# A change to a kernel

A Trainium2 kernel in raw Bass. Each change is traced through the code before it is run; then its result is given, and at the end why.

## The inputs

From the reference program:

~~~python
D_MODEL = 1024
BATCH = 1
SEQ = 512
DEPTH = 2
N_A_LAYERS = DEPTH // 2
N_B_LAYERS = DEPTH - N_A_LAYERS
HEAD_DIM = 64
SB_HEADS = D_MODEL // HEAD_DIM
NSA_HEADS = D_MODEL // HEAD_DIM
NSA_KV_GROUPS = 4
NSA_HPG = NSA_HEADS // NSA_KV_GROUPS
CMP_LEN = 32
CMP_STRIDE = 16
CMP_HIDDEN = 256
SEL_LEN = 64
SEL_TOPK = 16
WINDOW = 512
D_FF = 4 * D_MODEL
ROPE_THETA = 500000.0
ROT_DIM = HEAD_DIM // 4
Q_BLOCK = 128
NORM_EPS = 1e-5
NEG = -1e30
FORCED_SCORE = 1e6
DEPTH_2 = 1
MIX_WIDTH = D_MODEL
SWA_Q_HEADS = 8
SWA_KV_HEADS = 2
SWA_GROUP = SWA_Q_HEADS // SWA_KV_HEADS
WINDOW_2 = 128
BLOCK = 128
DIFF_HEADS = 4
DIFF_VDIM = 2 * HEAD_DIM
SWA_Q_COLS = SWA_Q_HEADS * HEAD_DIM
SWA_KV_COLS = SWA_KV_HEADS * HEAD_DIM
DIFF_QK_COLS = DIFF_HEADS * 2 * HEAD_DIM
DIFF_V_COLS = DIFF_HEADS * DIFF_VDIM
IN_COLS = SWA_Q_COLS + 2 * SWA_KV_COLS + 2 * DIFF_QK_COLS + DIFF_V_COLS
SWA_OUT = SWA_Q_HEADS * HEAD_DIM
DIFF_OUT = DIFF_HEADS * DIFF_VDIM
MEM_LEN = 256
CROSS_HEADS = 4
def setup_inputs(seed=0):
    out = dict(first_inputs(seed))
    for name, value in second_inputs(seed + 1).items():
        if name != "x":
            out[name + "_2"] = value
    return out
def setup_inputs(seed=0):
    import zlib
    import numpy as np
    out = dict(_drawn_inputs(seed))
    spreads = {}
    factors = {'kv_norm': 8.0,
     'nsa_gate_b': 4.53,
     'g_mix_2': 4.641,
     'sinks_2': 8.0,
     'lambda_q1_2': 6.379,
     'lambda_k1_2': 4.569,
     'lambda_k2_2': 4.039,
     'g_diff_2': 5.433,
     'g_cross_2': 8.0,
     'g_mem_2': 8.0,
     'g_mlp_2': 10.011,
     'g_final_2': 8.33}
    for name, (base, spread) in spreads.items():
        noise = np.random.default_rng([zlib.crc32(name.encode()), seed]).standard_normal(out[name].shape)
        drawn = base * np.exp(spread * noise) if base else spread * noise
        out[name] = __import__('jax').numpy.asarray(drawn.astype(out[name].dtype))
    for name, factor in factors.items():
        out[name] = (out[name] * factor).astype(out[name].dtype)
    return out
~~~

## The kernel

This version passes the check below. Parts that the changes do not touch are left out, as marked.

~~~python
import concourse.bass as bass
from concourse import mybir
from concourse.alu_op_type import AluOpType as ALU
from contextlib import ExitStack
import numpy as np
F32 = mybir.dt.float32
F32R = mybir.dt.float32r
I32 = mybir.dt.int32
ACT = mybir.ActivationFunctionType
AXL = mybir.AxisListType
P = 128
S = 512
# ... lines 13 to 16 left out
HD = 64
# ... lines 18 to 20 left out
NCP = 32
EPS = 1e-5
NEG = -1e30
BIG = 3e38
TWO_PI = 6.283185307179586
TP1 = 6.28125
TP2 = float(np.float32(np.round((TWO_PI - TP1) * 2.0 ** 20) / 2.0 ** 20))
TP3 = float(np.float32(TWO_PI - TP1 - TP2))
PI_SAFE = 3.1415925
MAGIC = 12582912.0
LAM_INIT = 0.2
STAGES = [("sb_qkv", 12), ("sb_o", 4), ("mlp0", 32), ("kv", 15), ("nsa_o", 4),
          ("mlp1", 32), ("in", 9), ("out", 4), ("ckv", 8), ("cq", 4), ("co", 4), ("mlp2", 32)]
FIRST = {}
NBLK = 0
for _name, _n in STAGES:
    FIRST[_name] = NBLK
    NBLK += _n
KEYS = FIRST["kv"]
VALUES = (KEYS + 4, KEYS + 6)
SQUEEZE = ((KEYS + 5, KEYS + 7), (KEYS + 10, KEYS + 12))
GATE = KEYS + 8
QUERIES = (KEYS + 9, KEYS + 11, KEYS + 13, KEYS + 14)
GAINED = [KEYS, KEYS + 1, KEYS + 2, KEYS + 3, VALUES[0], VALUES[1], GATE, *QUERIES]
GAINS = ["mix0", "mlp0", "kv", "mix1", "mlp1", "final1", "mix2", "mem", "cross", "mlp2", "final2"]
LATE_PARTS = (((4, 6), (5, 6), (6, 6), (0, 7)), ((1, 7), (2, 7), (3, 7), (4, 7)), ((5, 7), (6, 7), (7, 6), (7, 7)))
def build_program(nc, dram, out):
    b = FIRST
    with ExitStack() as ctx:
        base = [(nc.sbuf_base + 63) // 64 * 64]
        def place(name, shape, dt=F32, at=None):
            size = 4 * int(np.prod(shape[1:]))
            size = (size + 31) // 32 * 32
            if at is None:
                at = base[0]
                base[0] += size
            return nc.alloc_sbuf_tensor_at(name, shape, dt, offset=at)
        def sem(name):
            return ctx.enter_context(nc.semaphore(name))
        KB = 1024
        x = place("x_res", [P, KT, S])
        HOFF = base[0]
        h_hi = place("h_hi", [P, KT, S], F32R)
        h_lo = place("h_lo", [P, KT, S], F32R)
        w_raw = place("w_raw", [P, 2, KT, BLK])
        w_hi = place("w_hi", [P, 2, KT, BLK], F32R)
        w_lo = place("w_lo", [P, 2, KT, BLK], F32R)
        OOFF = base[0]
        o_hi = place("o_hi", [P, KT, S], F32R)
        o_lo = place("o_lo", [P, KT, S], F32R)
        AOFF = base[0]
        base[0] += 48 * KB
        NOFF = base[0]
        nrm = place("nrm", [P, 2, S])
        rstd = place("rstd", [P, S])
# ... lines 76 to 82 stand in the diff
        stick_mask = place("stick_mask", [P, 2, 2, 5 * P], at=XOFF)
        m_causal = place("m_causal", [P, S])
        m_swa = place("m_swa", [P, 2 * P])
        m_cmp = place("m_cmp", [P, QT, NCP])
        ident = place("ident", [P, P])
        ones = place("ones", [P, P])
        cosT = place("cosT", [P, S])
        sinT = place("sinT", [P, S])
        gain = place("gain", [P, len(GAINS), KT])
        gate_b = place("gate_b", [P, 48])
        sinks = place("sinks", [P, 8])
        nsink = place("nsink", [P, 8])
        cpos = place("cpos", [P, 2, 16])
        w2c = place("w2c", [P, 2, 2, HD])
        anyv = place("anyv", [P, 4])
        invf = place("invf", [P, 1])
        gdiff = place("gdiff", [P, 1])
        neglam = place("neglam", [P, 1])
        x_max, x_bias, x_sum, x_rcp = (place("x_" + n, [P, 4, QT]) for n in ("max", "bias", "sum", "rcp"))
        n_min, n_sum, n_rcp = (place("n_" + n, [P, 4, 2, 2]) for n in ("min", "sum", "rcp"))
        eps_c = place("eps_c", [P, 2])
        rcol = place("rcol", [P, QT])
        gain12 = place("gain12", [P, KT])
        hid_buf = place("hid_buf", [P, 2, S], at=NOFF)
        lamw = place("lamw", [P, 4, HD], at=AOFF + 32 * KB)
        lams = place("lams", [P, 8], at=AOFF + 34 * KB)
        lamp = place("lamp", [P, HD], at=AOFF + 35 * KB)
        assert base[0] <= nc.sbuf_usable_end, (base[0], nc.sbuf_usable_end)
        sb_qk = place("sb_qk", [P, 16, S], at=AOFF)
        v_sb = place("v_sb", [P, QT, 2 * S], at=AOFF + 32 * KB)
        step_raw = place("step_raw", [P, KT, S], at=OOFF + 16 * KB)
        left = place("left", [P, 3, 2, 5 * P], at=HOFF)
        leftT = place("leftT", [P, 2, 2, 5 * P], at=HOFF + 15 * KB)
        scaled_rows = place("scaled_rows", [P, 2, S], at=NOFF)
        tok_raw = place("tok_raw", [P, 4, 4, BLK], at=AOFF)
        tok_lo = place("tok_lo", [P, 4, 4, BLK], F32R, at=AOFF)
        tok_hi = place("tok_hi", [P, 4, 4, BLK], F32R, at=AOFF + 16 * KB)
        sum_raw = place("sum_raw", [P, 4, 4, P], at=AOFF + 32 * KB)
        sum_lo = place("sum_lo", [P, 4, 4, P], F32R, at=AOFF + 32 * KB)
        sum_hi = place("sum_hi", [P, 4, 4, P], F32R, at=AOFF + 40 * KB)
        warm = place("warm", [P, S], F32R, at=AOFF)
        first_product = place("first_product", [P, BLK], at=XOFF)
        sq2 = place("sq2", [P, S], at=XOFF + 2 * KB)
        e_cmp = place("e_cmp", [P, 2, 4, S], at=AOFF)
        kv_nat = place("kv_nat", [P, 8, S], at=AOFF + 16 * KB)
        b_raw = place("b_raw", [P, 16, 4, NCMP], at=AOFF + 40 * KB)
        k_slc = place("k_slc", [P, 4, S], at=AOFF + 32 * KB)
        k_win = place("k_win", [P, 4, S], at=AOFF + 40 * KB)
        q_plain = place("q_plain", [P, KT, S], at=AOFF)
        q_rot = place("q_rot", [P, KT, S], at=AOFF + 16 * KB)
        n_probs = place("n_probs", [P, 4, 2, 5 * P], at=HOFF)
        n_early = place("n_early", [P, 2, 2, 5 * P], at=OOFF + 6 * KB + 1024)
        n_probsT = place("n_probsT", [P, 2, 2, 5 * P], at=HOFF + 20 * KB)
# ... lines 136 to 141 stand in the diff
        turned_near = place("turned_near", [P, 2, S], at=NOFF)
        turned_far = place("turned_far", [P, 6, S], at=OOFF + 20 * KB)
        turned_keys = place("turned_keys", [P, 4, S], at=AOFF + 8 * KB)
        angle = place("angle", [P, 2, S], at=OOFF + 26 * KB)
        rope_i = place("rope_i", [P, S], I32, at=OOFF + 30 * KB)
        swapped = place("swapped", [P, 8, S], at=OOFF)
        inp = place("inp", [P, 13, S], at=AOFF)
        va = place("va", [P, QT, P], at=AOFF + 26 * KB)
        vd = place("vd", [P, QT, 512], at=AOFF + 28 * KB)
        ka_dup = place("ka_dup", [P, 2, S], at=AOFF + 36 * KB)
        od = place("od", [P, 4, S], at=AOFF + 40 * KB)
        va_T = place("va_T", [P, S], at=AOFF + 40 * KB)
        f_early = place("f_early", [P, 2, 2, 5 * P], at=OOFF + 16 * KB)
        f_probs = place("f_probs", [P, 4, 2, 5 * P], at=HOFF)
        f_probsT = place("f_probsT", [P, 2, 2, S], at=HOFF + 20 * KB)
        d_sq = place("d_sq", [P, S], at=XOFF)
        f_min, f_nm, f_sink, f_sum, f_rcp = (place("f_" + n, [P, 4, 2, 2], at=XOFF + (4 + i) * KB)
                                             for i, n in enumerate(("min", "nm", "sink", "sum", "rcp")))
        d_sum = place("d_sum", [P, 4, QT], at=XOFF + 9 * KB)
        q_hi = place("q_hi", [P, KT, S], F32R, at=AOFF)
        mk_hi = place("mk_hi", [P, KT, MEM], F32R, at=AOFF + 16 * KB)
        q_raw = place("q_raw", [P, KT, S], at=OOFF)
        q_lo = place("q_lo", [P, KT, S], F32R, at=OOFF)
        mk_raw = place("mk_raw", [P, 4, 4, MEM], at=OOFF + 16 * KB)
        mk_lo = place("mk_lo", [P, 4, 4, MEM], F32R, at=OOFF + 16 * KB)
        c_v = place("c_v", [P, 2, D], at=AOFF + 24 * KB)
        mem = place("mem_in", [P, KT, MEM], at=AOFF + 32 * KB)
        m_lo = place("m_lo", [P, KT, MEM], F32R, at=AOFF + 4 * KB)
        m_hi = place("m_hi", [P, KT, MEM], F32R, at=AOFF + 40 * KB)
        x_probs = place("x_probs", [P, 2, QT, MEM], at=AOFF + 32 * KB)
        x_probsT = place("x_probsT", [P, 2, 2, S], at=AOFF + 40 * KB)
        x_turned_hi = place("x_turned_hi", [P, 2, 2, S], F32R, at=AOFF + 40 * KB)
        x_turned_lo = place("x_turned_lo", [P, 2, 2, S], F32R, at=XOFF)
        macc = place("macc", [P, MEM], at=AOFF)
        msq = place("msq", [P, MEM], at=AOFF + 2 * KB)
        mrstd = place("mrstd", [P, MEM], at=AOFF + KB)
        ps = ctx.enter_context(nc.psum_tensor("ps", [P, 8, S], F32))
        flat = ps[:, :, :].rearrange("p a b -> p (a b)")
        raw_landed = [sem("raw_landed0"), sem("raw_landed1")]
        hi_ready, split_ready = sem("hi_ready"), sem("split_ready")
        tile_done, tile_free = sem("tile_done"), sem("tile_free")
        x_landed = [sem("x_landed%d" % i) for i in range(4)]
        w_landed = [sem("w_landed%d" % i) for i in range(3)]
        wf_hi, wf_lo, sums_landed = sem("wf_hi"), sem("wf_lo"), sem("sums_landed")
        first_landed, const_landed, mem_landed, pos_landed = sem("first_landed"), sem("const_landed"), sem("mem_landed"), sem("pos_landed")
        out_stored, shifted, dup_k, dup_a = sem("out_stored"), sem("shifted"), sem("dup_k"), sem("dup_a")
        sq_ready, acc_ready, sum_done = sem("sq_ready"), sem("acc_ready"), sem("sum_done")
        std_ready, rstd_ready = sem("std_ready"), sem("rstd_ready")
        mem_hi, mem_split, mem_squared, mem_added, final1_ready = (sem(n) for n in (
            "mem_hi", "mem_split", "mem_squared", "mem_added", "final1_ready"))
        rstd_copied, xg_ready, xp_ready = (sem(n) for n in ("rstd_copied", "xg_ready", "xp_ready"))
        hhi_ready, h_ready, xn_ready = sem("hhi_ready"), sem("h_ready"), sem("xn_ready")
        hid_y, hid_hi, hid_ready, hid_scaled = sem("hid_y"), sem("hid_hi"), sem("hid_ready"), sem("hid_scaled")
        tok_made, tok_gained, tok_high, tok_ready = sem("tok_made"), sem("tok_gained"), sem("tok_high"), sem("tok_ready")
        sums_made, sums_high, plain_high, plain_ready = sem("sums_made"), sem("sums_high"), sem("plain_high"), sem("plain_ready")
        product_done, product_copied, product_added = sem("product_done"), sem("product_copied"), sem("product_added")
        warm_ready = sem("warm_ready")
        late_done, late_free = sem("late_done"), sem("late_free")
        k_mask, k_s, k_left, k_scan, k_scaled, k_step, k_shi, k_slo, k_t, k_c, k_pv, k_hi, k_lo = (sem("k_" + n) for n in (
            "mask", "s", "left", "scan", "scaled", "step", "shi", "slo", "t", "c", "pv", "hi", "lo"))
        inputs_high, inputs_low = sem("inputs_high"), sem("inputs_low")
        c_s, c_mx, c_nm, c_p, c_rc, c_pn, c_t, c_c0, c_c1, c_pv, c_ohi, c_olo = (sem("x_" + n) for n in (
            "s", "mx", "nm", "p", "rc", "pn", "t", "c0", "c1", "pv", "ohi", "olo"))
        n_s, n_mx, n_nm, n_p, n_rc, n_pn, n_pv, n_ohi, n_olo = (sem("n_" + n) for n in (
            "s", "mx", "nm", "p", "rc", "pn", "pv", "ohi", "olo"))
# ... lines 207 to 213 stand in the diff
        trig_v, trig_a = sem("trig_v"), sem("trig_a")
        r_swapped, r_sines, r_cosines, r_turned = sem("r_swapped"), sem("r_sines"), sem("r_cosines"), sem("r_turned")
        f_s, f_mx, f_low, f_bias, f_snk, f_p, f_den, f_rc, f_scaled, f_a, f_t, f_c0, f_c1, f_pv, f_hi, f_lo = (sem("f_" + n) for n in (
            "s", "mx", "low", "bias", "snk", "p", "den", "rc", "scaled", "a", "t", "c0", "c1", "pv", "hi", "lo"))
        va_turned, va_ready = sem("va_turned"), sem("va_ready")
        d_od, d_squared, d_summed, d_log, d_rstd, d_scaled, d_turned, d_hi, d_lo = (sem("d_" + n) for n in (
            "od", "squared", "summed", "log", "rstd", "scaled", "turned", "hi", "lo"))
        def wait(eng, s, value):
            if not isinstance(value, int) or value > 0:
                eng.wait_ge(s, value)
        def f32(ap):
            return ap.bitcast(F32)
        def span(start, n):
            return bass.ds(start, n) if not isinstance(start, int) else slice(start, start + n)
        def norm(first, splits, squares, parts):
            return dict(first=first, splits=splits, squares=squares, parts=parts)
        sq, acc, acc2 = nrm[:, 0, :], nrm[:, 1, :], rstd[:, :]
        g_of = lambda name: gain[:, GAINS.index(name), :]
        x_split = lambda g: (x, S, g, h_hi, h_lo)
        NORMS = dict(
            mix0=norm(None, [x_split(g_of("mix0"))], [(x, S, None, acc)], "T"),
            mlp0=norm(b["sb_o"], [x_split(g_of("mlp0"))], [(x, S, None, acc)], "T"),
            kv=norm(b["kv"] - 4, [x_split(None)], [(x, S, None, acc)], "TN"),
            mlp1=norm(b["nsa_o"], [x_split(g_of("mlp1"))], [(x, S, None, acc)], "T"),
            mix2=norm(b["in"] - 4, [x_split(gain12)], [(x, S, None, acc), (x, S, g_of("final1"), acc2)], "double"),
            mem=norm(None, [], [], "memory"),
            cross=norm(b["out"], [x_split(g_of("cross"))], [(x, S, None, acc)], "T"),
            mlp2=norm(b["co"], [x_split(g_of("mlp2"))], [(x, S, None, acc)], "T"),
            final2=norm(NBLK - 4, [], [(x, S, None, acc)], "columns"))
        counts = [0, 0, 0]
        for i, k in enumerate(NORMS.values()):
            k.update(i=i, h0=counts[0], s0=counts[1], a0=counts[2])
            counts[0] += KT * len(k["splits"])
            counts[1] += KT * len(k["squares"])
            counts[2] += max(0, KT - 1) * len(k["squares"]) + (k["parts"] == "double") - (k["parts"] == "columns")
            k["a1"] = counts[2]
        def square_of(name, t, p):
            if name == "mix0":
                return rstd[:, :] if t % 2 == 0 else sq
            return sq2[:, :] if p else sq
        def square_free(k, name, t, p):
            if name == "mix0":
                return k["a0"] + t - 2
            return k["a0"] + len(k["squares"]) * (t - 2) + p + 1 if t > 1 else 0
        def scalar_tile(act, name, t, squares=True, splits=True, final=None):
            k = NORMS[name]
            if name == "mix0":
                act.wait_ge(x_landed[t // 2], 16)
            elif final is not None:
                act.wait_ge(*final)
            else:
                act.wait_ge(tile_free, 4 + 2 * k["first"] + t + 1)
            for src, n, g, hi, lo in k["splits"] if splits else []:
                act.activation(hi[:, t, 0:n], src[:, t, :], ACT.Copy, scale=1.0 if g is None else g[:, t:t + 1]).then_inc(hhi_ready, 1)
            m = len(k["squares"])
# ... lines 269 to 370 left out
        def tensor_idle(pe, rows, n):
            for _ in range(n):
                pe.matmul(ps[:, IDLE_BANK, :], rows[:, 0:P], rows, start=True, stop=True)
# ... lines 374 to 416 left out
        def gained_parts(blk):
# ... lines 418 to 421 left out
            return [(BLK * k, HD if blk == GATE else BLK, g[:, k:k + 1]) for k in range(KT)]
# ... lines 423 to 465 left out
        def part_of_first(c):
            return slice(2 * c, 2 * c + 2)
# ... lines 468 to 487 left out
        def tensor_first(pe):
            pe.wait_ge(tile_free, 2)
            for k in range(KT):
# ... lines 491 to 493 left out
                for j in (0, 1):
                    w = slice(j * P, j * P + P)
# ... lines 496 to 498 left out
        def tensor_block_T(pe, blk, par, r_hi, r_lo, n, ready=None, tiles=(0, 1), root=None, order=tuple(range(KT)), last=None, inner=None,
# ... lines 500 to 505 left out
            for j in tiles:
# ... lines 507 to 509 left out
                for k in order:
# ... lines 511 to 520 left out
                    w = slice(j * P, j * P + P)
# ... lines 522 to 527 left out
            for j in tiles if late else ():
                for k in behind:
                    if j == 0:
                        wait(pe, *(ready(k) if callable(ready) else (ready[0], ready[1] + ready[2] * k + 1)))
                    w = slice(j * P, j * P + P)
# ... lines 533 to 943 left out
        def tensor_sb(pe):
            def scores(k):
                p = k // 2
                for i in (0, 1):
# ... lines 948 to 950 left out
                    for e in (0, 1):
                        r = slice(HD * e, HD * e + HD)
# ... lines 953 to 964 left out
            def values(k):
# ... lines 966 to 969 left out
                for n, (j, t) in enumerate(BLOCKS[k % 2]):
                    for e in (0, 1):
                        mm = pe.matmul(ps[HD * e:HD * e + HD, 7, P * t:P * t + P], v_sb[:, j, P * p + HD * e:P * p + HD * e + HD],
# ... lines 973 to 991 left out
        def scalar_sb(act):
            def beta(k):
                wait(act, k_t, k - 2)
                for i in (0, 1):
# ... lines 996 to 998 left out
                    act.activation(left_of(k)[:, :, at:at + w], ps[:, bank:bank + 2, 0:w], ACT.Sigmoid,
                                   scale=-HD ** -0.5).then_inc(k_left, 1)
# ... lines 1001 to 1043 left out
        def pool_sb(pool):
# ... lines 1045 to 1053 left out
            for t in range(KT):
                rows, step = scaled_rows[:, t % 2, :], step_raw[:, t, :]
                pool.tensor_tensor(rows, x[:, t, :], rstd[:, :], ALU.mult).then_inc(k_scaled, 1)
                pool.wait_ge(k_scaled, t + 1)
                pool.tensor_scalar(step[:, 0:1], rows[:, 0:1], -1.0, None, ALU.mult)
                pool.tensor_tensor(step[:, 1:S], rows[:, 0:S - 1], rows[:, 1:S], ALU.subtract).then_inc(k_step, 1)
# ... lines 1060 to 1069 left out
        def tensor_cross(pe):
            def scores(h):
                wait(pe, c_p, h)
                pe.wait_ge(inputs_low, inputs_done(h, "q"))
                for t in range(QT):
                    for kc in range(2):
                        rows = slice(P * t, P * t + P)
                        mm = three(pe, ps[:, SCORE_BANK + t // 2, MEM * (t % 2):MEM * (t % 2) + MEM],
                                   q_hi[:, 2 * h + kc, rows], q_lo[:, 2 * h + kc, rows], mk_hi[:, 2 * h + kc, :], mk_lo[:, h, kc, :],
# ... lines 1079 to 1088 left out
            def values(h):
# ... lines 1090 to 1097 left out
                for mt in range(2):
                    for j in range(2):
                        if h < SPLIT_VALUES:
                            cols = slice(P * mt, P * mt + P)
# ... lines 1102 to 1262 left out
        def diff_rows(c):
            return slice(HD * c, HD * c + HD)
        def tensor_mixed(pe):
# ... lines 1266 to 1304 left out
            def values(n):
# ... lines 1306 to 1314 left out
                else:
# ... lines 1316 to 1321 left out
                    for m, (j, t) in enumerate(blocks(n)):
                        for e in (0, 1):
                            mm = pe.matmul(ps[HD * e:HD * e + HD, 6 + p % 2, P * t:P * t + P],
                                           va[:, j, HD * (p // 2):HD * (p // 2) + HD], turned[:, S * e + P * m:S * e + P * m + P],
# ... lines 1326 to 1420 left out
        def vector_mixed(dve):
            def largest(n):
                wait(dve, f_t, n - 3)
                for i in (0, 1):
# ... lines 1425 to 1428 left out
                    for e in (0, 1):
                        ins = dve.tensor_tensor_reduce(weights_of(n)[:, e, at:at + w], ps[:, bank(n, i, e), off:off + w], mask, -HD ** -0.5, BIG,
# ... lines 1431 to 1511 left out
                    each(m)
                    if m == NF + 2:
                        between(dve)
            def each(m):
                if 4 <= m < NF:
                    largest(m)
                if 4 <= m < NF + 2:
                    combine(m - 2)
                if 4 <= m < NF + 1:
                    inverse(m - 1)
                if m in (8, 10, 11):
                    sums((8, 10, 11).index(m))
                if m in (13, 14):
                    scale_diff(m - 13)
                if 3 <= m < NF + 3:
                    copy(m - 3)
                if 4 <= m < NF + 4:
                    output(m - 4)
                if NF - 2 <= m < NF:
                    low_diff(m - NF + 2)
            return first, second, rest
        def pool_mixed(pool):
            for n in range(NF):
                pool.wait_ge(f_rc, n + 1)
                if n >= ND:
                    for i in (0, 1):
                        t, at, k0, w = part(n, i)
                        both = weights_of(n)[:, :, at:at + w]
                        ins = pool.tensor_tensor(both, both, f_rcp[:, n % 4, :, i].unsqueeze(2).broadcast_to([P, 2, w]), ALU.mult)
                    ins.then_inc(f_scaled, 1)
                else:
                    for i in (0, 1):
                        t, at, k0, w = part(n, i)
                        ins = pool.tensor_scalar(weights_of(n)[:, 1, at:at + w], weights_of(n)[:, 1, at:at + w],
                                                 f_rcp[:, n % 4, 1, i:i + 1], neglam[:, 0:1], ALU.mult, ALU.mult)
                    ins.then_inc(f_scaled, 1)
                if n in (5, 7, 9):
                    h = (n - 5) // 2
                    pool.wait_ge(d_od, h + 1)
                    wait(pool, d_summed, h)
                    pool.tensor_tensor(d_sq[:, :], od[:, h, :], od[:, h, :], ALU.mult).then_inc(d_squared, 1)
        cs_max, cs_sum, cs_gate = (sem("cs_" + n) for n in ("max", "sum", "gate"))
        GROUPS = 4
        NSA = []
        for g in range(GROUPS):
            units = [(g, 2 * g + i, half, br) for i in (0, 1) for half in (0, 1) for br in (0, 1)]
            units.insert(2 if g == 0 else 0, (g, None, 0, 0))
            NSA += units
        NU = len(NSA)
        CMP_AT = [NSA.index((g, None, 0, 0)) for g in range(GROUPS)]
        TURN_AT = {4 + 3 * i: 6 + i for i in range(6)}
        EARLY_N = 2
        LAST_OF = {p: max(n for n in range(NU) if NSA[n][1] == p) for p in range(2 * GROUPS)}
        n_keys = (k_slc, k_win)
        def probs_of(n):
# ... lines 1567 to 1572 stand in the diff
            def scores(n):
                g, p, half, br = NSA[n]
                if p is None:
                    wait(pe, n_mx, 2 * n)
                    if g == 0:
                        pe.wait_ge(ccmp_done, 3)
                    for t in range(QT):
                        for i in (0, 1):
                            at = 4 * NCP * t + 2 * NCP * i
                            mm = pe.matmul(ps[:, 0, at:at + 2 * NCP], q_plain[:, 2 * g + i, P * t:P * t + P],
                                           k_cmp[:, g, :, :].rearrange("p a b -> p (a b)"), start=True, stop=True)
                    mm.then_inc(n_s, 2)
                    return
                if half + br == 0:
                    pe.wait_ge(t_turned, 5 + p)
                for i in (0, 1):
                    t, at, w = segment(half, i)
                    wait(pe, n_mx, 2 * (n - 1) + i + 1)
                    for e in (0, 1):
                        r = slice(HD * e, HD * e + HD)
                        mm = pe.matmul(ps[:, score_at(n, i, e), 0:w], q_rot[r, p, P * t:P * t + P], n_keys[br][r, g, 0:w],
                                       start=True, stop=True)
                    mm.then_inc(n_s, 1)
            def turn(n):
                g, p, half, br = NSA[n]
                pe.wait_ge(n_pn, n + 1)
                if n == 0:
                    pe.wait_ge(n_mx, 2 * EARLY_N)
                wait(pe, n_c0, n)
                wait(pe, n_c1, n_heads(n))
                if p is None:
                    for t in range(QT):
                        mm = pe.transpose(ps[:, 4, P * t:P * t + P], pcmp[:, P * t:P * t + P], ident[:, :])
                else:
                    for e in (0, 1):
                        for m, (j, t) in enumerate(BLOCKS[half]):
                            at = segment(half, TILES[half].index(t))[1] + P * j
                            c = 4 * S + P * (5 * e + m)
                            mm = pe.transpose(flat[:, c:c + P], probs_of(n)[:, e, at:at + P], ident[:, :])
                mm.then_inc(n_t, 1)
            def values(n):
                g, p, half, br = NSA[n]
                if p is None:
                    return
                rows = lambda e: slice(HD * e, HD * e + HD)
                if half + br == 0:
                    wait(pe, n_olo, p)
                pe.wait_ge(n_c0, n + 1)
                pe.wait_ge(n_c1, n_heads(n) + 1)
# ... lines 1622 to 1630 stand in the diff
                                       n_probsT[:, n % 2, e, P * m:P * m + P], start=(half + br == 0 and m == 0),
                                       stop=(half == 1 and br == 1 and m == 4))
                mm.then_inc(n_pv, 1)
            def first_scores(pe):
                pe.wait_ge(dup_k, 256)
                pe.wait_ge(g_ready, 1)
                pe.wait_ge(cgel, 5)
                scores(0)
            def rest():
                turn(0)
                scores(2)
                values(0)
                scores(3)
                for m in range(4, NU):
                    scores(m)
                    if m >= 5:
                        values(m - 4)
                    turn(m - 3)
                values(NU - 4)
                turn(NU - 3)
                pe.wait_ge(n_mx, 2 * NU)
            def second():
                values(NU - 3)
                turn(NU - 2)
            def third():
                values(NU - 2)
                turn(NU - 1)
            return first_scores, lambda: scores(1), rest, {1: second, 4: third, 7: lambda: values(NU - 1)}
        def scalar_nsa(act):
            def expo(n):
                g, p, half, br = NSA[n]
                if p is None:
                    act.wait_ge(n_nm, g + 1)
                    act.activation(pcmp[:, :], pcmp[:, :], ACT.Exp, scale=HD ** -0.5).then_inc(n_p, 1)
                    return
                act.wait_ge(n_mx, 2 * n + 2)
                for i in (0, 1):
                    t, at, w = segment(half, i)
                    for e in (0, 1):
                        ins = act.activation(probs_of(n)[:, e, at:at + w], probs_of(n)[:, e, at:at + w], ACT.Exp, scale=-1.0,
                                             bias=n_min[:, n % 4, e, i:i + 1], accum_out=n_sum[:, n % 4, e, i:i + 1])
                ins.then_inc(n_p, 1)
            def copy(n):
                g, p, half, br = NSA[n]
                act.wait_ge(n_t, n + 1)
                if p is None:
                    wait(act, n_pv, n_heads(CMP_AT[g - 1]) if g > 1 else 0)
                    act.wait_ge(t_turned, 6)
                    act.activation(cmpT[:, g % 2, :], ps[:, 4, :], ACT.Copy).then_inc(n_c0, 1)
                    return
                wait(act, n_pv, n_heads(n) - 1)
                act.activation(n_probsT[:, n % 2, :, :].rearrange("p a b -> p (a b)")[:, 0:S], ps[:, 4, :], ACT.Copy).then_inc(n_c0, 1)
            def high(n):
                p = NSA[n][1]
                if p is not None and LAST_OF[p] == n:
# ... lines 1686 to 1698 left out
        rows_of = lambda ap: ap.rearrange("p (a b) -> p a b", b=NCP)
        cmp4 = lambda ap: ap.rearrange("p (a b) -> p a b", a=QT)
        over_rows = lambda k: cstat[:, k, :].unsqueeze(2).broadcast_to([P, 16, NCP])
        def vector_nsa(dve):
            def largest(n):
                g, p, half, br = NSA[n]
                if p is None:
# ... lines 1706 to 1708 left out
                    dve.tensor_tensor(heads(pcmp[:, :]), heads(ps[:, 0, :]), m_cmp[:, :, :].unsqueeze(2).broadcast_to([P, QT, 4, NCP]),
# ... lines 1710 to 1716 left out
                for i in (0, 1):
                    t, at, w = segment(half, i)
                    dve.wait_ge(n_s, 2 * n + i + 1)
                    for e in (0, 1):
                        ins = dve.tensor_tensor_reduce(probs_of(n)[:, e, at:at + w], ps[:, score_at(n, i, e), 0:w], m_causal[:, S - w:S],
                                                       -HD ** -0.5, BIG, ALU.add, ALU.min, n_min[:, n % 4, e, i:i + 1])
# ... lines 1723 to 1847 left out
        def tensor_compress(pe, c, half):
# ... lines 1849 to 1852 left out
            for k in range(KT):
                r = slice((16 * c + 8 * half + k) * TC, (16 * c + 8 * half + k + 1) * TC)
# ... lines 1855 to 1857 left out
        def tensor_turn_hidden(pe):
# ... lines 1859 to 1861 left out
            mm.then_inc(cturned, 1)
        def tensor_compressed(pe):
            pe.wait_ge(cgel, 5)
            pe.wait_ge(tile_free, 4 + 2 * QUERIES[2] + 2)
            for rows in (slice(0, HD), slice(HD, P)):
                for m in range(2):
                    pe.matmul(ps[rows, 2, 0:TC], w2c[:, 0, m, :], cact[:, m, :], start=(m == 0), stop=(m == 1))
            for g in range(4):
                for m in range(2):
                    mm = pe.matmul(ps[:, 3, HD * g:HD * g + HD], cval[:, m, g, :, :].rearrange("p a b -> p (a b)"),
# ... lines 1872 to 1875 left out
        def pool_compress(pool):
            pool.wait_ge(tile_free, 4 + 2 * (b["kv"] + 2))
            pool.memset(k_cmp[:, :, :, :], 0.0).then_inc(half_ready, 1)
            pool.memset(e_cmp[:, :, :, S - 1:S], 0.0).then_inc(half_ready, 1)
            pool.wait_ge(half_ready, 2)
            for c in range(2):
                for g in range(4):
                    src = kv_nat[HD * (g % 2):HD * (g % 2) + HD, 2 * c + g // 2, :]
                    pool.dma_start(e_cmp[0:HD, c, g, :], src).then_inc(shifted, 16)
                    pool.dma_start(e_cmp[HD:P, c, g, 0:S - 1], src[:, 1:S]).then_inc(shifted, 16)
            pool.wait_ge(shifted, 256)
            for c in range(2):
                wait(pool, b_split, c)
                for g in range(4):
                    e = e_cmp[:, c, g, 0:16 * 32].rearrange("p (n j l) -> p j n l", j=8, l=2)
                    for half in range(2):
                        n = slice(half, half + NCMP)
                        pool.tensor_tensor(b_raw[:, 8 * half:8 * half + 8, g, :], e[:, :, n, 0],
                                           cpos[:, c, 8 * half:8 * half + 8].unsqueeze(2).broadcast_to([P, 8, NCMP]),
                                           ALU.add).then_inc(b_added, 1)
            pool.wait_ge(t_turned, 4)
            pool.wait_ge(b_split, 2)
            for dst, t0 in ((k_slc, 4), (k_win, 6)):
                for g in range(4):
                    for half in range(2):
                        pool.dma_start(dst[HD * half:HD * half + HD, g, :],
                                       kv_nat[HD * (g % 2):HD * (g % 2) + HD, t0 + g // 2, :]).then_inc(dup_k, 16)
        raw_rows = b_raw[:, :, :, :].rearrange("p a b c -> p (a b c)")
        def scalar_rows(c):
            def high(act):
                act.wait_ge(b_added, 8 * (c + 1))
                act.wait_ge(tile_done, 2 * KEYS)
                act.activation(bh[:, 16 * TC * c:16 * TC * (c + 1)], raw_rows, ACT.Copy).then_inc(b_hi, 1)
            return high
        def vector_rows(c):
            def low(dve):
                dve.wait_ge(b_hi, c + 1)
                dve.tensor_tensor(bl[:, 16 * TC * c:16 * TC * (c + 1)], raw_rows, f32(bh[:, 16 * TC * c:16 * TC * (c + 1)]),
                                  ALU.subtract).then_inc(b_split, 1)
            return low
        def vector_squeezed(dve, c):
            dve.wait_ge(tile_done, 2 * SQUEEZE[c][1] + 2)
            dve.tensor_copy(cpre[0:TC, BLK * c:BLK * c + BLK], ps[0:TC, SQUEEZE_BANK[c], 0:BLK]).then_inc(tile_free, 2)
        hu, hw, he = cpre[0:TC, :], cwork[0:TC, :], cexpb[0:TC, :]
        def vector_gelu_argument(dve):
            dve.wait_ge(tile_free, 4 + 2 * SQUEEZE[1][1] + 2)
            dve.tensor_tensor(hw, hu, hu, ALU.mult).then_inc(cgel, 1)
            dve.wait_ge(cgel, 1)
            dve.tensor_scalar(hw, hw, 0.044715, 1.0, ALU.mult, ALU.add).then_inc(cgel, 1)
            dve.wait_ge(cgel, 2)
            dve.tensor_tensor(he, hw, hu, ALU.mult).then_inc(cgel, 1)
        def scalar_gelu(act):
            act.wait_ge(cgel, 3)
            act.activation(he, he, ACT.Sigmoid, scale=2.0 * 0.7978845608028654).then_inc(cexp, 1)
            act.preload_act_table_set("exp_and_others")
        def vector_gelu(dve):
            dve.wait_ge(cexp, 1)
# ... lines 1933 to 1950 stand in the diff
                done[0] += 1
                ins.then_inc(trig_v, 1)
                dve.wait_ge(trig_v, done[0])
            ang, n = angle[:, 0, :], angle[:, 1, :]
            if table == 0:
                dve.wait_ge(pos_landed, 16)
                link(dve.tensor_copy(n, rope_i[:, :]))
                link(dve.tensor_scalar(ang, n, invf[:, 0:1], None, ALU.mult))
            for shift, add, dst in [((0.0, 0.0, sinT), (0.25, TWO_PI / 4, cosT))[table]]:
                link(dve.tensor_scalar(n, ang, 1.0 / TWO_PI, shift, ALU.mult, ALU.add))
                link(dve.tensor_scalar(n, n, MAGIC, None, ALU.add))
                link(dve.tensor_scalar(n, n, -MAGIC, None, ALU.add))
                link(dve.scalar_tensor_tensor(out=dst[:, :], in0=n, scalar=-TP1, in1=ang, op0=ALU.mult, op1=ALU.add))
                link(dve.scalar_tensor_tensor(out=dst[:, :], in0=n, scalar=-TP2, in1=dst[:, :], op0=ALU.mult, op1=ALU.add))
                link(dve.scalar_tensor_tensor(out=dst[:, :], in0=n, scalar=-TP3, in1=dst[:, :], op0=ALU.mult, op1=ALU.add))
                link(dve.tensor_scalar(dst[:, :], dst[:, :], add, PI_SAFE, ALU.add, ALU.min))
                link(dve.tensor_scalar(dst[:, :], dst[:, :], -PI_SAFE, None, ALU.max))
        def scalar_trig(act, table):
            act.wait_ge(trig_v, 10 + 8 * table)
            t = (sinT, cosT)[table]
            act.activation(t[:, :], t[:, :], ACT.Sin).then_inc(trig_a, 1)
        FIRST_CONSTS = [("eps", eps_c), ("ones", ones)]
        CONSTS = [("m_stick", m_stick), ("m_causal", m_causal), ("m_swa", m_swa), ("m_cmp", m_cmp), ("ident", ident),
                  ("cos1", cosT), ("sin1", sinT),
                  ("gate_b", gate_b), ("sinks", sinks), ("cpos", cpos), ("w2c", w2c), ("anyv", anyv), ("invf", invf),
                  ("gdiff", gdiff), ("lamw", lamw)]
        def full(t):
            return t[tuple(slice(None) for _ in t.shape)]
        def vector_consts(dve):
            dve.wait_ge(const_landed, 16 * len(CONSTS))
            for k in range(2):
                dve.tensor_tensor_reduce(lamp[:, :], lamw[:, 2 * k, :], lamw[:, 2 * k + 1, :], 1.0, 0.0, ALU.mult, ALU.add,
                                         lams[:, k:k + 1]).then_inc(lam_s, 1)
                dve.wait_ge(lam_s, k + 1)
            dve.wait_ge(lam_e, 1)
            dve.tensor_tensor(lams[:, 4:5], lams[:, 3:4], lams[:, 2:3], ALU.subtract).then_inc(lam_s, 1)
            dve.wait_ge(lam_s, 3)
            dve.tensor_scalar(neglam[:, :], lams[:, 4:5], -LAM_INIT, None, ALU.add).then_inc(lam_s, 1)
            dve.tensor_scalar(nsink[:, :], sinks[:, :], -1.0, None, ALU.mult).then_inc(lam_s, 1)
            dve.tensor_scalar(gdiff[:, :], gdiff[:, :], 1.0 - LAM_INIT, None, ALU.mult).then_inc(lam_s, 1)
            dve.tensor_tensor(gain12[:, :], g_of("final1"), g_of("mix2"), ALU.mult).then_inc(lam_s, 1)
            dve.wait_ge(lam_s, 7)
            dve.engine_nop().then_inc(consts_ready, 1)
        def scalar_consts(act):
            act.wait_ge(lam_s, 2)
            act.activation(lams[:, 2:4], lams[:, 0:2], ACT.Exp).then_inc(lam_e, 1)
        GATE_BANK = 4
        def tensor_gate_block(pe):
            par = GATE % 2
            pe.wait_ge(part_ready, GAINED.index(GATE) + 1)
            pe.wait_ge(tile_free, 2 * GATE + 1)
            for k in range(KT):
                if k == KT // 2:
                    pe.wait_ge(split_ready, GATE + 1)
                mm = three(pe, ps[0:HD, 2 * par, :], w_hi[:, par, k, 0:HD], w_lo[:, par, k, 0:HD], h_hi[:, k, :], h_lo[:, k, :],
                           k == 0, k == KT - 1)
            mm.then_inc(tile_done, 2)
        def tensor_gates(pe):
            pe.wait_ge(tile_free, 4 + 2 * GATE + 2)
            for t in range(QT):
                mm = pe.transpose(ps[:, GATE_BANK, P * t:P * t + HD], gates_T[:, P * t:P * t + P], ident[0:HD, 0:HD])
# ... lines 2012 to 2048 left out
        def _(pool):
# ... lines 2050 to 2058 left out
            for k in range(2):
                for half in range(2):
                    pool.dma_start(ka_dup[HD * half:HD * half + HD, k, :], inp[HD * k:HD * k + HD, 12, :]).then_inc(dup_a, 16)
# ... lines 2062 to 2202 left out
        def _(dve):
# ... lines 2204 to 2255 left out
            dve.tensor_tensor(gates_T[:, :], ps[0:HD, 2 * (GATE % 2), :], rstd[0:HD, :], ALU.mult).then_inc(tile_free, 2)
# ... lines 2257 to 2345 left out
HEAD_ORDER = np.concatenate([np.arange(0, 8), np.arange(16, 40), np.arange(8, 16), np.arange(40, HD)])
def head_order(w):
    return w.reshape(w.shape[0], -1, HD)[:, :, HEAD_ORDER].reshape(w.shape)
def constants():
# ... lines 2350 to 2359 left out
    n = np.arange(NCP)[None, None, :]
# ... lines 2361 to 2370 left out
    inv2 = (f(10000.0) ** (-np.arange(0, HD, 2, dtype=f) / f(HD))).astype(f)
# ... lines 2372 to 2377 left out
def layout(i):
# ... lines 2379 to 2397 left out
    rows = lambda a: np.ascontiguousarray(np.broadcast_to(a, (P,) + a.shape))
    lam = np.stack([i["lambda_q1_2"][0], i["lambda_k1_2"][0], i["lambda_q2_2"][0], i["lambda_k2_2"][0]])
    w2c = i["cmp_w2"].reshape(2, 2, P, HD).transpose(2, 0, 1, 3).copy()
    w2c[:, 0] = w2c[:, 0][:, :, HEAD_ORDER]
    d = dict(
        wstream=np.stack(blocks), xT=features(i["x"][0]), memT=features(i["mem_2"][0]),
        gains=np.ascontiguousarray(np.stack(gains).reshape(len(GAINS), KT, P).transpose(2, 0, 1)),
        gate_b=rows(i["nsa_gate_b"][0]), sinks=rows(i["sinks_2"][0]), lamw=rows(lam),
        cpos=np.ascontiguousarray(i["cmp_pos"].reshape(2, 16, P).transpose(2, 0, 1)),
        w2c=np.ascontiguousarray(w2c),
        gdiff=np.ascontiguousarray(i["g_diff_2"][0][:, None]), positions=rows(i["positions_2"][0]))
# ... lines 2409 to 2421 left out
~~~

## The check

Each version is built for the chip and then run in the instruction-level simulator with its race detector on. The run must end, and the outputs must be finite and agree with the reference within bounds. A version can fail by a data race, a semaphore race, a deadlock, NaN or inf, wrong values, a read of memory that it has not written, or a refusal by the build. The simulator fills memory that was never written with NaN and refuses most reads of bytes that still belong to an earlier tile.

## Change 1, to the kernel above

~~~diff
--- before.py
+++ after.py
@@ -76,7 +76,7 @@
         XOFF = base[0]
         v_kv = place("v_kv", [P, QT, S])
         k_cmp = place("k_cmp", [P, 4, 2, NCP])
-        v_cmp = place("v_cmp", [P, 4, HD])
+        v_cmp = place("v_cmp", [P, 3, 4, HD])
         gates = place("gates", [P, QT, 48])
         pcmp = place("pcmp", [P, S])
         m_stick = place("m_stick", [P, P], at=XOFF + 10 * KB)
@@ -136,6 +136,7 @@
         cmpT = place("cmpT", [P, 2, S], at=NOFF + KB)
         cstat = place("cstat", [P, 4, 16], at=NOFF)
         cpre, cwork, cexpb = (place("c" + n, [P, 2 * BLK], at=OOFF + 2 * i * KB) for i, n in enumerate(("pre", "work", "expb")))
+        v_first = place("v_first", [P, 4, HD], at=OOFF + 4 * KB)
         cact = place("cact", [P, 2, 4 * NCMP], at=OOFF + 6 * KB)
         cval = place("cval", [P, 2, 4, 4, NCP], at=OOFF + 16 * KB)
         gates_T = place("gates_T", [HD, S], at=OOFF + 20 * KB)
@@ -207,7 +208,7 @@
         n_t, n_c0, n_c1 = sem("n_t"), sem("n_c0"), sem("n_c1")
         b_added, b_hi, b_split, half_ready, cgel, cexp, ccmp, ccmp_done = (sem("c_" + n) for n in (
             "add", "bhi", "bsplit", "half", "gel", "exp", "cmp", "done"))
-        cturned = sem("c_turned")
+        cturned, v_cleared = sem("c_turned"), sem("v_cleared")
         part_high, part_ready, gates_turned = sem("part_high"), sem("part_ready"), sem("gates_turned")
         t_swapped, t_sines, t_cosines, t_turned = sem("t_swapped"), sem("t_sines"), sem("t_cosines"), sem("t_turned")
         gsum, g_ready, lam_s, lam_e, consts_ready = sem("gsum"), sem("g_ready"), sem("lam_s"), sem("lam_e"), sem("consts_ready")
@@ -1567,6 +1568,8 @@
             return n_early[:, n, :, :] if n < EARLY_N else n_probs[:, n % 4, :, :]
         def score_at(n, i, e):
             return (4 if n < EARLY_N else 0) + 2 * i + e
+        def v_padded(g):
+            return v_cmp[:, g - 1, :, :] if g else v_first[:, :, :]
         def n_heads(n):
             return sum(NSA[m][1] is not None for m in range(n))
         def tensor_nsa(pe):
@@ -1622,9 +1625,7 @@
                 if half + br == 2:
                     pe.wait_ge(n_c0, CMP_AT[g] + 1)
                     for e in (0, 1):
-                        hh = 2 * (p % 2) + e
-                        r = slice(NCP * hh, NCP * hh + NCP)
-                        pe.matmul(ps[rows(e), 7, :], v_cmp[r, g, :], cmpT[r, g % 2, :], start=False, stop=False)
+                        pe.matmul(ps[rows(e), 7, :], v_padded(g)[:, 2 * (p % 2) + e, :], cmpT[:, g % 2, :], start=False, stop=False)
                 for m, (j, t) in enumerate(BLOCKS[half]):
                     for e in (0, 1):
                         mm = pe.matmul(ps[rows(e), 7, P * t:P * t + P], v_kv[:, j, BLK * br + HD * g:BLK * br + HD * g + HD],
@@ -1933,18 +1934,25 @@
             dve.tensor_tensor(hw, he, hu, ALU.mult).then_inc(cgel, 1)
         def vector_turned(dve):
             dve.memset(cval[:, :, :, :, NCMP:NCP], 0.0)
+            dve.memset(v_cmp[:, :, :, :], 0.0).then_inc(v_cleared, 1)
             dve.wait_ge(cturned, 1)
             dve.tensor_copy(cact[:, :, :], ps[:, 6, 0:2 * TC].rearrange("p (m n) -> p m n", m=2))
             for m in range(2):
                 four = ps[:, 6, TC * (2 + m):TC * (3 + m)].rearrange("p (g n) -> p g n", g=4).unsqueeze(2).broadcast_to([P, 4, 4, NCMP])
                 ins = dve.tensor_copy(cval[:, m, :, :, 0:NCMP], four)
             ins.then_inc(cgel, 1)
+            dve.memset(v_first[:, :, :], 0.0).then_inc(v_cleared, 1)
         def vector_compressed(dve):
             dve.wait_ge(ccmp, 1)
             for e in (0, 1):
                 r = slice(HD * e, HD * e + HD)
                 dve.tensor_copy(k_cmp[r, :, e, 0:NCMP], ps[r, 2, 0:TC].rearrange("p (g n) -> p g n", g=4)).then_inc(ccmp_done, 1)
-            dve.tensor_copy(v_cmp[:, :, :], ps[:, 3, 0:4 * HD].rearrange("p (g n) -> p g n", g=4)).then_inc(ccmp_done, 1)
+            dve.wait_ge(v_cleared, 2)
+            for h in range(4):
+                r = slice(NCP * h, NCP * h + NCP)
+                dve.tensor_copy(v_first[r, h, :], ps[r, 3, 0:HD])
+                ins = dve.tensor_copy(v_cmp[r, :, h, :], ps[r, 3, HD:4 * HD].rearrange("p (g n) -> p g n", g=3))
+            ins.then_inc(ccmp_done, 1)
         def vector_trig(dve, table):
             done = [10 * table]
             def link(ins):
~~~

### Trace

**Step 1. The diff, hunk by hunk.**
- `v_cmp` goes from `[P, 4, HD]` to `[P, 3, 4, HD]`; `gates`, `pcmp` and all later unaliased tiles move up.
- New `v_first` `[P, 4, HD]` at OOFF+4 KB.
- New semaphore `v_cleared`.
- New helper `v_padded(g)`: `v_first` for g=0, else `v_cmp[:, g - 1]`.
- The compressed-value product in `values` contracts 128 rows instead of 32; output stays bank 7.
- `vector_turned` gains two memsets, each incrementing `v_cleared`.
- `vector_compressed` waits for `v_cleared` 2, then makes eight copies from bank 3 in place of one; `ccmp_done` increments once at the end.

**Step 2. Space and moved addresses.** `v_cmp` was 4·64·4 = 1024 B and becomes 3072 B, so growth is 2 KB. With KT 8, QT 4 and BLK 128, the tiles before XOFF take 16+32+24+32+48+6 = 158 KB. The XOFF group took 12.75 KB and the tables after it about 11 KB, near 182 KB in all; after the change it is near 184 KB. The Trainium skill's SBUF page gives about 208 KB usable, so the margin is far above 5 KB.

Relative to XOFF: `v_kv` 0–8 KB, `k_cmp` 8–9, `v_cmp` 9–12, `gates` 12–12.75, `pcmp` 12.75–14.75. Among the fixed aliases are `stick_mask` 0–10, `m_stick` 10–10.5, `x_turned_lo` 0–8, `f_rcp` at 8, `d_sum` at 9. Is any alive when `v_cmp` is cleared? `m_stick` and `stick_mask` serve the stick-breaking stage, whose output feeds `sb_o`, `mlp0` and then `kv`. The clearing sits after the GELU of the `kv` stage. `d_sum` belongs to the mixed stage, after `nsa_o` and `mlp1`. The old `gates` overlap with `m_stick` merely becomes a `v_cmp` overlap.

**Step 3. The bytes of `v_first`.** It covers OOFF+4 to +5 KB. The line `at=OOFF + 2 * i * KB` puts `cpre` at 0–1, `cwork` at 2–3 and `cexpb` at 4–5 KB, so `v_first` lies exactly on `cexpb`. Is `he` dead at `dve.memset(v_first[:, :, :], 0.0)`? Its writers are the Vector product in `vector_gelu_argument` and the Sigmoid, which increments `cexp`. The visible last reader is `dve.tensor_tensor(hw, he, hu, ALU.mult).then_inc(cgel, 1)`, the fourth `cgel`. The result goes into `hw`, which is what remains to be turned. The memset follows `dve.wait_ge(cturned, 1)`, and `cturned` comes from the transposes of that result. The body of `tensor_turn_hidden` is left out, but even if it touched `he`, `cturned` is incremented by its last transpose. The clear is therefore behind every visible access.

**Step 4. Later owners of those bytes.** `o_hi` tile p occupies OOFF+2p to 2p+2 KB, so p=2 takes 4–6 KB. `v_first` is read for g=0 only, that is p=0 and p=1. Group 0 is units 0–8 with its compressed unit at 2; the reads occur in `values(4)` (p=0, half 1, branch 1) and `values(8)` (p=1). The `o_hi` write for p=2 is in `high`, at unit `LAST_OF[2]`, group 1. Its body is left out, but it evacuates the bank-7 sums of p=2, made by TensorE after `values(8)`; matmuls complete in program order. Tiles 0 and 1 end at 4 KB.

Other neighbours: `cact` 6–7, `n_early` 7–17, `cval` 16–20, `gates_T` 20–22, `turned_far` 20–32 KB. None touches 4–5 KB. `swapped` does, but in the mixed stage. The `bh` and `bl` placements are not printed; their products precede the squeeze that feeds `he`, so an overlap would already be finished with.

**Step 5. `v_cleared`.** Increments: the memset of `v_cmp` makes 1, the memset of `v_first` makes 2, both on Vector. The sole wait is `dve.wait_ge(v_cleared, 2)`. Both increments are needed for 2, so there is no ambiguity. Could the wait precede the second memset in the queue? `dve.wait_ge(ccmp, 1)` depends on `tensor_compressed`, which waits for `cgel` 5, whose fifth increment is in `vector_turned`; that function must come first. The second memset follows the fifth `cgel` but depends on nothing from TensorE. No cycle, and the write-after-write from memset to copies is fenced by completion. The count of `cgel` itself stays 5.

**Step 6. The copies.** Bank 3 holds `cval[:, m, g, :, :]` transposed through the matmul: 128 output rows are (4 replicas, 32 positions), columns HD·g. Trip h=0: rows 0–31, `v_first[0:32, 0, :]` from columns 0–63, then `v_cmp[0:32, :, 0, :]`, shape [32, 3, 64], from columns 64–255 seen as (3, 64). Trip h=2: rows 64–95, slot 2. Trip h=3: rows 96–127. Shapes agree; each copy starts in one quadrant, has one PSUM input and writes fp32 SBUF, which Vector may do.

**Step 7. Does the last increment cover all eight?** `ccmp_done` reaches 3 on the last `v_cmp` copy. The Trainium skill's PSUM page calls the VectorE queue strict FIFO, while the VectorE page warns that its DRAIN is no fence for a same-engine read-after-write. No Vector instruction here reads these tiles; readers are on TensorE behind the semaphore of the last, strictly later, copy. The eight regions are disjoint. `scores(2)` holds `pe.wait_ge(ccmp_done, 3)` before any `values` that reads a padded tile: `rest` runs `scores(2)` before `values(0)`. Later bank-3 writes by units 2 and up stand behind the same wait.

**Step 8. The new product.** Before: head hh = 2(p%2)+e took rows 32hh of both operands. Now stationary is `v_padded(g)[:, hh, :]` [128, 64], moving is `cmpT[:, g%2, :]` [128, 512], output 64 rows at 64e in bank 7, one full bank. This is the same form as the `v_kv` product beside it. Rows outside hh are zero by memset, rows inside hold the values; row 31 of each block is zero from the `cval` padding.

Can the other rows of `cmpT` be NaN? They are the other heads of group g: `scores` fills 4·2·64 = 512 columns of bank 0, `pcmp` covers all 512, and four transposes fill all 128 rows of `cmpT`. All those rows are used by some head of the group anyway, so they must be finite, and finite times zero adds nothing. p=1, e=1: slot 3, correct; g=3: `v_cmp[:, 2]`, in range.

**Step 9. Lifetime of `cmpT`.** Each product now reads the rows of other heads. `copy` overwrites slot g%2 after `n_pv` reaches `n_heads(CMP_AT[g - 1])`. For g=2, `CMP_AT[1]` is 9 and the count is 8: all of group 0 is finished. The read is also behind `pe.wait_ge(n_c0, CMP_AT[g] + 1)`. Whole-slot lifetime was already the unit.

**Step 10. Weighing.** No fault found. The riskiest new access is the `v_first` clear over `cexpb`, closed by `dve.wait_ge(cturned, 1)`; next is its later reuse as `o_hi` tile 2, closed by group 0 finishing first. Residual doubt lies in unprinted lines. The forecast is a pass with the same values as before.

Verdict before the run: it passes the check (chance of passing: 91 in 100).

### Result

The version passed the check. It also gave the right result on a Trainium2 chip.

## Why change 1 passed

A near version failed with a data race:

~~~text
RaceCondition: Single-core race (core 0)
WRITE(v_first_127) without proper synchronization with prior op READ(cexpb_126) which is DVE instruction #530, but this WRITE is only synchronized with DVE instructions through #521.
Prior Instruction I-15560 : DVE TensorTensor wait:S[c_exp]>=1 out=[dt.float32@cwork_125_set:[[512, 124], [1, 512]]] in=[dt.float32@cexpb_126_set:[[512, 124], [1, 512]], dt.float32@cpre_124_set:[[512, 124], [1, 512]]] op=AluOpType.mult  update:S[c_gel]++1
Current Instruction I-15568 : DVE Memset out=[dt.float32@v_first_127_set:[[256, 128], [1, 256]]] mode=Const constant=0  update:S[v_cleared]++1
~~~

From that version to this one:

~~~diff
--- before.py
+++ after.py
@@ -1935,5 +1935,4 @@
         def vector_turned(dve):
             dve.memset(cval[:, :, :, :, NCMP:NCP], 0.0)
-            dve.memset(v_first[:, :, :], 0.0).then_inc(v_cleared, 1)
             dve.memset(v_cmp[:, :, :, :], 0.0).then_inc(v_cleared, 1)
             dve.wait_ge(cturned, 1)
@@ -1943,4 +1942,5 @@
                 ins = dve.tensor_copy(cval[:, m, :, :, 0:NCMP], four)
             ins.then_inc(cgel, 1)
+            dve.memset(v_first[:, :, :], 0.0).then_inc(v_cleared, 1)
         def vector_compressed(dve):
             dve.wait_ge(ccmp, 1)
~~~

The easiest place to break was the clear of `v_first`, placed `at=OOFF + 4 * KB`, where the third of `cpre, cwork, cexpb` also starts: its kilobyte is the first half of `cexpb`, whose row is 512 columns, or 2 KB, in the message. The GELU's last product still reads `cexpb` there. In this version the clear stands after `dve.wait_ge(cturned, 1)`, and `cturned` is incremented by the turning of that product's result, so the read has completed before the clear starts.

The near version differs only in that place: its clear stood before the wait. The message names exactly that pair: `DVE TensorTensor` I-15560, reading `cexpb_126` and updating `c_gel`, and `DVE Memset` I-15568 writing `v_first_127`, both on Vector. It says the write is synchronized only through #521 while the read is #530. The deciding rule comes from the message: following on the same queue did not count as ordering; a completed wait which implies that the read completed does. The VectorE page agrees in part: a DRAIN is no data-visibility fence, though its measured cases are reads after writes.

The values hold because both memsets zero the other heads' rows, `dve.wait_ge(v_cleared, 2)` stands before the copies, and `pe.wait_ge(ccmp_done, 3)` before the readers.

The trace in hindsight. The forecast was right. Step 3 decided it: it found the shared bytes and closed them by `dve.wait_ge(cturned, 1)`, the line the near version's clear preceded. Three details are false. Steps 2 and 3 took BLK as 128, but the 512 columns of `cpre`, `cwork` and `cexpb` in the message, each `[P, 2 * BLK]`, make it 256. So in step 3 `cpre` is at 0–2, `cwork` at 2–4 and `cexpb` at 4–6 KB, and `v_first` lies on the first half of `cexpb`, not exactly on it; the overlap and its closing stand. In step 2 the three weight tiles take 48 KB, not 24, so 182 KB stand before XOFF and about 207.6 KB in all after the change: the margin to about 208 KB is under 1 KB, not far above 5 KB, and the build's assert accepted it. Step 5 says the second memset depends on nothing from TensorE, yet it stands behind `dve.wait_ge(cturned, 1)`; there is still no cycle. Recounted: `v_cmp` 1024 to 3072 B, `v_first` 1024 B over half of `cexpb`, `CMP_AT[1]` 9 with 8 head units before it, fifth `cgel` unchanged. Step 3 rested on the left-out body of `tensor_turn_hidden`; that the fourth `cgel` goes with a write of `hw` is printed in the diff's context, and the message confirms the product writes `cwork` and updates `c_gel`. Step 4 rested on left-out `high`, and on unprinted `bh` and `bl` places; step 2's totals used constants whose lines are left out. The pass settles those doubts for the checker, and the stated right result on the chip agrees for that run.

To carry over. When a new tile is laid over a scratch tile and cleared on the engine that last read the scratch, check that the clear stands after a wait which implies that read completed, since queue order alone was refused here.
